# A change to a kernel

A Trainium2 kernel in raw Bass. Each change is traced through the code before it is run; then its result is given, and at the end why.

## The inputs

From the reference program:

~~~python
D_MODEL = 1024
BATCH = 1
SEQ = 256
DEPTH = 2
N_MEM = 256
BRANCH_WIDTH = 512
N_BRANCH = 3
MLA_HEADS = 8
MLA_NOPE = 64
MLA_ROPE = 32
MLA_QK = MLA_NOPE + MLA_ROPE
MLA_V = BRANCH_WIDTH // MLA_HEADS
Q_RANK = 384
KV_RANK = 256
ROPE_THETA = 10000.0
Q_BLOCK = 128
SG_CHUNK = 128
SG_GROUPS = 4
SG_WIDTH = BRANCH_WIDTH
X_HEADS = 4
X_HEAD_DIM = BRANCH_WIDTH // X_HEADS
D_FF = 2688
N_EXPERTS = 8
TOP_K = 2
D_FF_EXPERT = 3584
N_DENSE = (DEPTH + 1) // 2
N_MOE = DEPTH // 2
EPS = 1e-6
P_DQ = Q_RANK
P_DKV = KV_RANK
P_KR = MLA_ROPE
P_SG = 2 * SG_WIDTH
P_XQ = X_HEADS * X_HEAD_DIM
P_GATE = N_BRANCH * D_MODEL
P_TOTAL = P_DQ + P_DKV + P_KR + P_SG + P_XQ + P_GATE
SPLITS = [P_DQ, P_DQ + P_DKV, P_DQ + P_DKV + P_KR, P_DQ + P_DKV + P_KR + P_SG,
          P_DQ + P_DKV + P_KR + P_SG + P_XQ]
kernel_name = 'hybrid_mla_sgmlp_mem_moe_encoder'
~~~

The reference program's inputs, by name, type and shape:

~~~text
x: float32 [1, 256, 1024]
mem: float32 [1, 256, 1024]
positions: int32 [1, 256]
g_mix: float32 [2, 1024]
w_in: float32 [2, 1024, 5280]
g_q: float32 [2, 384]
g_kv: float32 [2, 256]
w_uq: float32 [2, 384, 768]
w_uk: float32 [2, 256, 512]
w_uv: float32 [2, 256, 512]
g_sg: float32 [2, 512]
w_s: float32 [2, 4, 128, 128]
b_s: float32 [2, 4, 128]
g_mem: float32 [1024]
w_mkv: float32 [2, 1024, 1024]
w_br: float32 [2, 3, 512, 1024]
b_gate: float32 [2, 3, 1024]
w_out: float32 [2, 1024, 1024]
g_ffn: float32 [2, 1024]
dense_w1: float32 [1, 1024, 2688]
dense_w3: float32 [1, 1024, 2688]
dense_w2: float32 [1, 2688, 1024]
w_router: float32 [1, 1024, 8]
moe_w1: float32 [1, 8, 1024, 3584]
moe_w3: float32 [1, 8, 1024, 3584]
moe_w2: float32 [1, 8, 3584, 1024]
g_final: float32 [1024]
~~~

## The kernel

This version passes the check below. Parts that the changes do not touch are left out, as marked.

~~~python
from contextlib import ExitStack
import numpy as np
import concourse.bass as bass
from concourse import mybir
F32 = mybir.dt.float32
F32R = mybir.dt.float32r
I32 = mybir.dt.int32
U32 = mybir.dt.uint32
ALU = mybir.AluOpType
ACT = mybir.ActivationFunctionType
AX_X = mybir.AxisListType.X
P = 128
CAP = 128
# ... lines 14 to 19 stand in the diff
EPS = 1e-6
TWO_PI = 6.283185307179586
# ... lines 22 to 24 left out
def plan_psum(depth, heads, x_heads, fcd, nblk):
    groups, used, turn = {}, [0] * 8, [0]
    def take(name, bank=None, among=(0, 1, 2, 3, 6, 7)):
        if bank is None:
            bank = among[turn[0] % len(among)]
# ... lines 30 to 39 stand in the diff
            take(("mv", l, t))
        for n in range(4):
            take(("nT", 3 * l + 1, n))
        for name in ("cq", "ckv", "sv", "su", "qx"):
            for t in range(2):
                take((name, l, t))
# ... lines 46 to 55 stand in the diff
            if step[0] != "O":
                take((step[0], l) + step[1:])
# ... lines 58 to 99 left out
def mixer_steps(heads, x_heads):
    steps = []
    fill = [(n, d) for n in (1, 2) for d in range(8)]
# ... lines 103 to 122 left out
def build(nc, x, mem, positions, g_mix, w_in, g_q, g_kv, w_uq, w_uk, w_uv, g_sg, w_s, b_s, g_mem,
          w_mkv, w_br, b_gate, w_out, g_ffn, dense_w1, dense_w3, dense_w2, w_router, moe_w1, moe_w3,
          moe_w2, g_final, out):
    DEPTH, D, PT = w_in.shape
    SEQ = x.shape[1]
    QR, KVR = g_q.shape[1], g_kv.shape[1]
    SG = g_sg.shape[1]
    G = w_s.shape[1]
    NBR, BW = w_br.shape[1], w_br.shape[2]
    NOPE, ROPE, H, XH = 64, 32, 8, 4
    QK = NOPE + ROPE
    FD, FE, NE = dense_w1.shape[2], moe_w1.shape[3], moe_w1.shape[1]
    T, KD = SEQ // P, D // P
    KB = BW // P
    FCD, FCM = FD // P, FE // P
    BD, BM = 2, 4
    ND, NM = -(-FCD // BD), FCM // BM
# ... lines 140 to 144 left out
    JOBS = NE * (-(-SEQ // CAP))
# ... lines 146 to 148 left out
    with ExitStack() as ctx:
        def sb(name, shape, dt=F32):
            return ctx.enter_context(nc.sbuf_tensor(name, shape, dt))
        def sem(name):
            return ctx.enter_context(nc.semaphore(name))
# ... lines 154 to 160 left out
        hn = sb("hn", [P, T, D])
        hT = [sb(f"hT_{i}", [P, KD, SEQ], F32R) for i in ("hi", "lo")]
        mT = [sb(f"mT_{i}", [P, KD, SEQ], F32R) for i in ("hi", "lo")]
        yT = [sb(f"yT_{i}", [P, 2, KB, SEQ], F32R) for i in ("hi", "lo")]
        cqkv = sb("cqkv", [P, T, QR + KVR + ROPE])
        cT = sb("cT", [P, 5, SEQ])
        sgv = sb("sgv", [P, T * SG])
        qxT = sb("qxT", [P, XH, SEQ])
        mkT = sb("mkT", [P, XH, SEQ])
        mv = sb("mv", [P, T, BW])
        pbuf = sb("pbuf", [P, T * D])
        ident = sb("ident", [P, P])
        lower = sb("lower", [P, P])
# ... lines 174 to 181 stand in the diff
        pos_f = sb("pos_f", [P, T])
        cos_t = sb("cos_t", [P, T, ROPE // 2])
        sin_t = sb("sin_t", [P, T, ROPE // 2])
        sumsq = sb("sumsq", [P, 12])
        rin = sb("rin", [P, 10])
# ... lines 187 to 193 left out
        wrt = sb("wrt", [P, KD, NE])
# ... lines 195 to 209 left out
        v_sb = scratch[:, 3072:3072 + T * BW].rearrange("p (t c) -> p t c", t=T)
# ... lines 211 to 220 left out
        sv = sgv[:, :].rearrange("p (t c) -> p t c", t=T)
        bs_row = hn[:, 0, 0:G * P]
        ws_raw = hn[:, 1, 0:G * P].rearrange("p (g j) -> p g j", g=G)
        wsT = hn[:, 1, G * P:].rearrange("p (g j) -> p g j", g=G)
        sig = cT[:, 0:2, :]
        ang = qxT[:, 0, 0:4 * T * ROPE // 2].rearrange("p (n t r) -> p n t r", n=4, t=T)
# ... lines 227 to 232 stand in the diff
        silu_m = junk.rearrange("p (n s) -> p n s", n=2)
# ... lines 234 to 248 stand in the diff
        ws_in = sem("ws_in")
        row_in = sem("row_in")
        pos_in = sem("pos_in")
        router_in = sem("router_in")
        gf_in = sem("gf_in")
        stored = sem("stored")
        raw_in = [sem(f"raw_in{i}") for i in range(RAW)]
        hi_ready = sem("hi_ready")
        lo_ready = sem("lo_ready")
        pool_step = sem("pool_step")
        consts = sem("consts")
# ... lines 260 to 268 left out
        vn_ready = sem("vn_ready")
# ... lines 270 to 276 left out
        silu_ready = sem("silu_ready")
        gap_ready = sem("gap_ready")
# ... lines 279 to 284 stand in the diff
        y_final = sem("y_final")
        def rows(w, c0, c1, r0=0, r1=None):
            r1 = w.shape[0] if r1 is None else r1
            return w[r0:r1, c0:c1].rearrange("(k p) c -> p k c", p=P)
        pieces, nth_piece = [], {}
        turn = 0
        def piece(key, slots, *parts, split=True, slot=None):
            nonlocal turn
            n_split = sum(1 for p in pieces if p[3] is not None)
            if slot is None:
                slot = turn % slots
                turn += 1
            nth_piece[key] = len(pieces)
            pieces.append((key, slot, parts, n_split if split else None))
        for l in range(DEPTH):
# ... lines 300 to 327 left out
            if l % 2 == 0:
                j = l // 2
                for b in range(ND + 1):
                    if b < ND:
                        z = min((b + 1) * BD * P, FD)
                        for name, w in (("w1", dense_w1), ("w3", dense_w3)):
                            piece((name, l, b), RAW, rows(w[j], b * BD * P, z))
                    if b:
# ... lines 336 to 341 stand in the diff
            if b:
                e_pieces += [("w2", b - 1, 0), ("w2", b - 1, 1)]
        e_pieces += [("w2", NM - 1, 0), ("w2", NM - 1, 1)]
# ... lines 345 to 351 stand in the diff
        def floats(n):
            return sum(src.shape[1] * src.shape[2] for src in pieces[n][2])
# ... lines 354 to 357 left out
        def full(eng, name, j=0):
            reached(eng, name, j)
            return banks[groups[name].bank]
        def read(eng, name, j=0):
            g = groups[name]
            eng.wait_ge(bank_free[g.bank], g.use + g.per * j)
        def free(ins, name):
            ins.then_inc(bank_free[groups[name].bank], 1)
# ... lines 366 to 373 left out
        def room(name, after=0):
            limit = marks[name][0] + after
            for m, n in enumerate(split_order):
                key, slot = pieces[n][:2]
                old = [("piece",) + pieces[split_order[m - SPLIT]][0]] if m >= SPLIT else []
                for q in range(n - 1, -1, -1):
                    if pieces[q][1] == slot:
                        if pieces[q][3] is None:
                            old.append(pieces[q][0])
                        break
                if slot >= MIX_RAW:
                    old.append(("o", key[1], T - 1))
                if any(marks[o][0] >= limit for o in old):
                    return m
# ... lines 388 to 407 stand in the diff
                           allow_small_or_imprecise_dtypes=True).then_inc(consts, 1)
            nc.gpsimd.iota(iota_e[:, :], pattern=[[1, NE]], base=0, channel_multiplier=0,
                           allow_small_or_imprecise_dtypes=True).then_inc(consts, 1)
            nc.gpsimd.memset(rank[:, :, :], -1.0).then_inc(consts, 1)
            nc.gpsimd.memset(comb[:, :, :], 0.0).then_inc(consts, 1)
        N_CONST = 6
        @block.tensor
        def _(pe):
            count, recording = 0, True
            def mark(ins, *names):
                nonlocal count
                count += 1
                ins.then_inc(products, 1)
                if recording:
                    for name in names:
                        marks[name] = [count, 0]
            def claim(name, j=0):
                g = groups[name]
                if g.use > 1:
                    pe.wait_ge(bank_free[g.bank], g.use - 1 + g.per * j)
                return banks[g.bank]
            def acc(bank, lhs, rhs, n):
                for k in range(n):
                    ins = nc.tensor.matmul(bank, lhs(k), rhs(k), start=(k == 0), stop=(k == n - 1))
                return ins
# ... lines 433 to 440 left out
            def weight(key, k):
                n = nth_piece[key]
                m = pieces[n][3]
                pe.wait_ge(lo_ready, m + 1)
                size = floats(n)
                return [w[:, m % SPLIT, 0:size].rearrange("p (k c) -> p k c", k=k) for w in (whi, wlo)]
            def raw_weight(key):
                n = nth_piece[key]
                raw_wait(pe, n)
                return raw[:, pieces[n][1], :]
# ... lines 451 to 459 stand in the diff
                    for t in range(T):
                        a = c * SEQ + t * P
                        ins = nc.tensor.transpose(b[:, a:a + P], src[:, t, tok(2 * n + c)], ident[:, :])
# ... lines 463 to 474 left out
            for l in range(DEPTH):
# ... lines 476 to 492 left out
                def transposed(name, src, norm=None):
                    for n in range(2):
                        w = weight((name, l, n), KD)
                        b = claim((name, l, n))
                        for c in range(2):
                            ins = acc3(b[:, c * SEQ:(c + 1) * SEQ], lambda a, k: w[a][:, k, tok(c)],
                                       lambda a, k: src[a][:, k, :], range(KD), True, True,
                                       None if n or c else norm)
# ... lines 501 to 506 stand in the diff
                token_major("cq", hT, 3 * l + 1)
                token_major("ckv", hT)
                token_major("sv", hT)
# ... lines 510 to 515 left out
                mark(ins, ("wsT", l))
                for t in range(T):
                    read(pe, ("ckv", l, t))
# ... lines 519 to 524 stand in the diff
                    w = raw_weight(("uq", l, n))[:, 0:3 * 384].rearrange("p (k c) -> p k c", k=3)
                    for t in range(T):
                        b = claim(("q", l, t, n))
# ... lines 528 to 530 left out
                for i, name in enumerate(("k", "v")):
                    for t in range(T):
# ... lines 533 to 545 stand in the diff
                    b = claim(name)
                    ins = acc3(b[:, 0:SEQ], lambda a, k: wg[a][:, k, tok(d % 2)], lambda a, k: hT[a][:, k, :],
                               range(KD), True, True)
# ... lines 549 to 561 left out
                for step in steps:
# ... lines 563 to 597 left out
                    elif kind in ("qT", "kT"):
# ... lines 599 to 601 left out
                        src = q_sb if kind == "qT" else k_sb
# ... lines 603 to 635 left out
                for n in range(2):
                    for k in range(2):
                        if n == 0:
                            pe.wait_ge(merged, KD * l + KD // 2 * (k + 1))
# ... lines 640 to 651 left out
                if l % 2 == 0:
                    def up(b_):
                        w1, w3 = weight(("w1", l, b_), KD), weight(("w3", l, b_), KD)
                        last = min(BD, FCD - b_ * BD) - 1
# ... lines 656 to 667 left out
                    def down(b_):
                        m = min(BD, FCD - b_ * BD)
                        w2 = weight(("w2", l, b_), m)
# ... lines 671 to 689 left out
            pe.wait_ge(router_in, 16)
# ... lines 691 to 699 left out
            pe.wait_ge(consts, N_CONST)
# ... lines 701 to 705 left out
            nc.tensor.matmul(b[:, 2 * NE:3 * NE], ones[:, :], mask[:, 0, :], start=True, stop=False)
            ins = nc.tensor.matmul(b[:, 2 * NE:3 * NE], ones[:, :], mask[:, 1, :], start=False, stop=True)
            mark(ins, ("rank", l))
# ... lines 709 to 716 stand in the diff
            def job(j):
                def e_weight(kind, b_, half):
                    i = e_at[kind, b_, half]
                    pe.wait_ge(lo_ready, E0 + i + 1 + PER_E * j)
# ... lines 721 to 735 left out
                def down(b_):
                    read(pe, ("eT", b_), j)
                    for half in range(2):
                        w = e_weight("w2", b_, half)
                        for n in range(2):
                            if b_ == 0 and half == 0:
                                claim(("ey", n), j)
                            last = b_ == NM - 1 and half == 1
# ... lines 744 to 751 left out
                for b_ in range(NM):
# ... lines 753 to 755 left out
                    up("w3", "e3", b_)
# ... lines 757 to 763 stand in the diff
                pe.wait_ge(sel_ready, j + 2)
# ... lines 765 to 768 left out
                read(pe, ("selT", 0), j)
                for n in range(2):
# ... lines 771 to 778 stand in the diff
                job(j)
# ... lines 780 to 788 left out
        def _(sp):
            last_in = {}
            def wait_slot(slot, scratch):
                if slot in last_in:
                    old = pieces[last_in[slot]]
                    if old[3] is None:
                        reached(sp, old[0])
                    else:
# ... lines 797 to 803 stand in the diff
                wait_slot(slot, key[1] if slot >= MIX_RAW and n_split is not None else None)
                offset = 0
                for src in parts:
                    chunks, width = src.shape[1], src.shape[2]
                    dst = raw[:, slot, offset:offset + chunks * width].rearrange("p (k c) -> p k c", k=chunks)
# ... lines 809 to 857 stand in the diff
                nonlocal n_hi
                for m in range(n_hi, m_end):
                    n = split_order[m]
                    raw_wait(act, n)
                    if m >= SPLIT:
                        reached(act, ("piece",) + pieces[split_order[m - SPLIT]][0])
                    nc.scalar.activation(whi[:, m % SPLIT, 0:floats(n)], raw[:, pieces[n][1], 0:floats(n)],
                                         ACT.Copy).then_inc(hi_ready, 1)
                n_hi = max(n_hi, m_end)
# ... lines 867 to 877 left out
            def norm_hi(i, dst, gain):
                for n in range(4):
                    b = full(act, ("nT", i, n))
                    for c in range(2):
                        k = 2 * n + c
                        ins = nc.scalar.activation(dst[0][:, k, :], b[:, c * SEQ:(c + 1) * SEQ], ACT.Copy,
                                                   scale=cols[:, gain + k:gain + k + 1])
                    ins.then_inc(hT_hi, 1)
# ... lines 886 to 898 stand in the diff
                        if l:
# ... lines 900 to 954 left out
                def unit_tanh(n, d):
# ... lines 956 to 962 left out
                    nc.scalar.activation(sig[:, u % 2, :], b[:, 0:SEQ], ACT.Tanh, scale=0.5,
                                         bias=half_gate[:, c:c + 1]).then_inc(tanh_ready, 1)
                own_squares()
                for step in steps:
# ... lines 967 to 987 left out
                    elif kind == "mo":
                        b = full(act, name)
                        nc.scalar.activation(yT[0][:, 1, step[1], :], b[:, 0:SEQ], ACT.Copy).then_inc(y_hi, 1)
# ... lines 991 to 997 left out
                for n in range(2):
                    hi_parts(room(("oT", l, n)))
                    b = full(act, ("oT", l, n))
                    nc.scalar.activation(yT[0][:, 0, 2 * n:2 * n + 2, :].rearrange("p h s -> p (h s)"), b[:, :],
                                         ACT.Copy).then_inc(y_hi, 1)
# ... lines 1003 to 1012 left out
                hi_parts(room(("out", l, 1, 1), 1))
# ... lines 1014 to 1020 stand in the diff
                            norm_hi(3 * l + 3, mT, c_of["mem"])
                        hi_parts(room(("up", l, c)))
# ... lines 1023 to 1028 stand in the diff
            def rows_T(name, n, j):
                b = full(act, name, j)
                for c in range(4):
                    ins = nc.scalar.activation(hselT[0][:, n, c * CAP:(c + 1) * CAP], b[:, c * CAP:(c + 1) * CAP],
                                               ACT.Copy, scale=cols[:, gain + 4 * n + c:gain + 4 * n + c + 1])
                ins.then_inc(rows_hi, 1)
# ... lines 1035 to 1041 stand in the diff
                        act.wait_ge(raw_in[i % RAW], 16 * (PER_E // RAW) * j + (e_base[i % RAW] + 16 * (i // RAW + 1)))
                        reached(act, ("e_piece",) + e_pieces[i - SPLIT], j if i >= SPLIT else j - 1)
                        nc.scalar.activation(whi[:, (E0 + i) % SPLIT, :], raw[:, i % RAW, :],
                                             ACT.Copy).then_inc(hi_ready, 1)
                    n_hi = max(n_hi, i_end)
                def hidden_hi(b_):
                    hi_parts(job_room(("eT", b_)))
                    b = full(act, ("eT", b_), j)
                    nc.scalar.activation(gated_m[0][:, b_ % 2, :], b[:, :], ACT.Copy).then_inc(g_hi, 1)
                for b_ in range(NM):
# ... lines 1052 to 1060 left out
                    else:
                        hi_parts(job_room(("selT", 0)))
# ... lines 1063 to 1075 stand in the diff
            overflow = act.value_load(more[0:1, 0:1], min_val=0, max_val=1)
            with act.If(overflow > 0):
# ... lines 1078 to 1083 left out
        def _(dve):
# ... lines 1085 to 1106 left out
            n_lo = 0
            def lo_parts(m_end):
                nonlocal n_lo
                for m in range(n_lo, m_end):
                    n = split_order[m]
                    size = floats(n)
                    dve.wait_ge(hi_ready, m + 1)
                    V.tensor_tensor(wlo[:, m % SPLIT, 0:size], raw[:, pieces[n][1], 0:size],
                                    whi[:, m % SPLIT, 0:size].bitcast(F32), ALU.subtract).then_inc(lo_ready, 1)
                n_lo = max(n_lo, m_end)
            def normalise(i, t):
                row_scale(i, t)
                V.tensor_scalar(hn[:, t, :], x_sb[:, t, :], rin[:, 6 + t:7 + t], None, ALU.mult).then_inc(hn_ready, 1)
            def normalise_memory():
                for t in range(T):
                    V.tensor_scalar(hn[:, t, :], hn[:, t, :], rin[:, 8 + t:9 + t], None, ALU.mult).then_inc(hn_ready, 1)
            def norm_lo(i, dst, gain):
                for n in range(4):
                    b = full(dve, ("nT", i, n))
                    dve.wait_ge(hT_hi, 4 * i + n + 1)
                    for c in range(2):
                        k = 2 * n + c
                        ins = V.scalar_tensor_tensor(out=dst[1][:, k, :], in0=b[:, c * SEQ:(c + 1) * SEQ],
# ... lines 1130 to 1146 stand in the diff
            for t in range(T):
                link(V.tensor_scalar(ang[:, 0, t, :], inv_freq[:, :], pos_f[:, t:t + 1], None, ALU.mult))
# ... lines 1149 to 1167 left out
            for l in range(DEPTH):
# ... lines 1169 to 1195 left out
                V.tensor_copy(nr[:, 0, 0:4], rin[:, 0:4]).then_inc(lat_inv, 1)
# ... lines 1197 to 1200 left out
                for t in range(T):
                    V.tensor_scalar(sv[:, t, :], sv[:, t, :], rin[:, 4 + t:5 + t], None,
                                    ALU.mult).then_inc(vn_ready, 1)
# ... lines 1204 to 1209 left out
                for n in range(3):
                    lo_parts(room(("cT", l, n)))
                    b = full(dve, ("cT", l, n))
                    for c in range(2 if n < 2 else 1):
                        k = 2 * n + c
# ... lines 1215 to 1224 stand in the diff
                for t in range(T):
                    lo_parts(room(("sg", l, t)))
# ... lines 1227 to 1233 left out
                for t in range(T):
                    read(dve, ("sg", l, t))
                    u = uT[:, :, t * P:(t + 1) * P]
# ... lines 1237 to 1242 stand in the diff
                    for t in range(T):
                        shape = [P, heads, h2]
# ... lines 1245 to 1259 left out
                def unit_merge(n, d):
# ... lines 1261 to 1273 left out
                    if n == 0:
                        link(V.tensor_copy(mT[0][:, d, :], mixT[:, d, :]))
                        V.tensor_tensor(mT[1][:, d, :], mixT[:, d, :], mT[0][:, d, :].bitcast(F32),
                                        ALU.subtract).then_inc(merged, 1)
                for step in steps:
# ... lines 1279 to 1282 left out
                    if kind in ("ms", "as"):
# ... lines 1284 to 1288 left out
                        V.tensor_scalar(nmax[:, nth % 2, :], rmax[:, nth % 2, :], -(XS if kind == "ms" else QS), None,
                                        ALU.mult).then_inc(max_ready, 1)
# ... lines 1291 to 1330 left out
                for n in range(2):
# ... lines 1332 to 1334 left out
                    part = [v[:, 0, 2 * n:2 * n + 2, :].rearrange("p h s -> p (h s)") for v in yT]
# ... lines 1336 to 1349 left out
                lo_parts(room(("out", l, 1, 1), 1))
                norm_lo(3 * l + 2, hT, c_of["ffn"] + l * KD)
# ... lines 1352 to 1358 stand in the diff
                            norm_lo(3 * l + 3, mT, c_of["mem"])
                        lo_parts(room(("up", l, c)))
                        dve.wait_ge(silu_ready, c + 1)
                        b = banks[groups["up", l, c].bank]
                        g = g32_d[:, c % 2, :]
                        part = [v[:, c // BD % 2, c % BD, :] for v in gated_d]
# ... lines 1365 to 1370 stand in the diff
            read(dve, ("logits", l))
            for t in range(T):
# ... lines 1373 to 1375 left out
            V.tensor_tensor(gap[:, 0, :], top_v[:, :, 1], top_v[:, :, 0], ALU.subtract).then_inc(gap_ready, 1)
            dve.wait_ge(consts, N_CONST)
# ... lines 1378 to 1403 left out
            V.tensor_scalar(more[:, :], most[:, 0:1], float(CAP), None, ALU.is_gt).then_inc(flag_ready, 1)
# ... lines 1405 to 1409 left out
            def rows_T(name, n, j, nth):
                b = full(dve, name, j)
                dve.wait_ge(rows_hi, nth)
                for c in range(4):
                    part = [v[:, n, c * CAP:(c + 1) * CAP] for v in hselT]
# ... lines 1415 to 1420 left out
            select(0)
# ... lines 1422 to 1428 stand in the diff
                        s = (E0 + i) % SPLIT
                        dve.wait_ge(hi_ready, PER_E * j + (E0 + i + 1))
                        V.tensor_tensor(wlo[:, s, :], raw[:, i % RAW, :], whi[:, s, :].bitcast(F32),
                                        ALU.subtract).then_inc(lo_ready, 1)
                    n_lo = max(n_lo, i_end)
                def hidden_lo(b_):
                    lo_parts(job_room(("eT", b_)))
                    b = full(dve, ("eT", b_), j)
                    dve.wait_ge(g_hi, NM * j + (b_ + 1))
                    free(V.tensor_tensor(gated_m[1][:, b_ % 2, :], b[:, :], gated_m[0][:, b_ % 2, :].bitcast(F32),
                                         ALU.subtract), ("eT", b_))
                for b_ in range(NM):
# ... lines 1441 to 1447 left out
                    if b_ == 1:
                        full(dve, ("selT", 0), j)
                        V.tensor_copy(cur[:, 0, :], rank[:, :, bass.ds(j + 1, 1)].rearrange("p t o -> p (t o)")).then_inc(cur_ready, 1)
# ... lines 1451 to 1463 stand in the diff
                        read(dve, name, j - 1)
                        b = full(dve, name, j)
# ... lines 1466 to 1471 stand in the diff
            overflow = dve.value_load(more[0:1, 0:1], min_val=0, max_val=1)
# ... lines 1473 to 1476 left out
            for t in range(T):
                row_scale(-1, t)
                V.scalar_tensor_tensor(out=hn[:, t, :], in0=x_sb[:, t, :], scalar=rin[:, 6 + t:7 + t], in1=gf_row,
                                       op0=ALU.mult, op1=ALU.mult).then_inc(y_final, 1)
# ... lines 1481 to 1495 left out
~~~

## The check

Each version is built for the chip and then run in the instruction-level simulator with its race detector on. The run must end, and the outputs must be finite and agree with the reference within bounds. A version can fail by a data race, a semaphore race, a deadlock, NaN or inf, wrong values, a read of memory that it has not written, or a refusal by the build. The simulator fills memory that was never written with NaN and refuses most reads of bytes that still belong to an earlier tile. The race detector takes semaphore waits and drains, with what follows from them, as order. Queue order serves between TensorE's matmuls and transposes, except in the row-tile case below; on another engine it does not order a compute instruction's write after an earlier compute instruction's read, whatever the distance. It also counts as data races, when nothing orders them, two engines on one PSUM bank and 32-partition quadrant, reads included; two matmuls from different row tiles of one tiling mode into one bank and quadrant; and two Pool instructions in which different Q7 cores both read or both write the same 16 partitions, the cores being counted from each operand's start partition. A wait on an engine's compute instruction covers its earlier compute instructions. Most reads of SBUF or PSUM bytes last written under another tensor's name are refused, padding included.

## Change 1, to the kernel above

~~~diff
--- before.py
+++ after.py
@@ -14,6 +14,7 @@
 RAW = 7
 MIX_RAW = 3
 SPLIT = 3
+EARLY = 2
 MEM_AT = 6
 SLOT = 2048
 HALF = 512
@@ -30,10 +31,11 @@
             turn[0] += 1
         used[bank] += 1
         groups[name] = Group(bank, used[bank])
+    take("mem_gain")
+    for n in range(4):
+        take(("nT", 0, n))
     take("vecs")
     for l in range(depth):
-        for n in range(4 if l == 0 else 0):
-            take(("nT", 3 * l, n))
         for n in range(2):
             take(("mk", l, n))
         for t in range(2):
@@ -46,10 +48,12 @@
         take(("wsT", l))
         for n in range(3):
             take(("cT", l, n))
+        for t in range(2):
+            take(("sg", l, t))
         for n in range(2):
             for t in range(2):
                 take(("q", l, t, n))
-        for name in ("k", "v", "sg"):
+        for name in ("k", "v"):
             for t in range(2):
                 take((name, l, t))
         for step in mixer_steps(heads, x_heads):
@@ -174,8 +178,8 @@
         ones = sb("ones", [P, P])
         iota_cap = sb("iota_cap", [P, CAP])
         iota_e = sb("iota_e", [P, NE])
-        n_vec = 2 * DEPTH * KD + KD + DEPTH * (3 + 2 + G) + DEPTH * NBR * KD
-        cols = sb("cols", [P, n_vec])
+        n_vec = 2 * DEPTH * KD + DEPTH * (3 + 2 + G) + DEPTH * NBR * KD
+        cols = sb("cols", [P, n_vec + KD])
         half_gate = sb("half_gate", [P, DEPTH * NBR * KD])
         inv_freq = sb("inv_freq", [P, ROPE // 2])
         pos_i = sb("pos_i", [P, T], I32)
@@ -227,6 +231,7 @@
         kr = cT[:, 2, 0:T * ROPE].rearrange("p (t o d) -> p t o d", t=T, o=1)
         gated_tmp = sgv[:, 0:2 * SEQ].rearrange("p (n s) -> p n s", n=2)
         vec_rows = sgv[0:n_vec, 0:P]
+        gain_rows = cqkv[0:KD, 0, 0:P]
         silu_d = junk.rearrange("p (n s) -> p n s", n=4)
         g32_d = pT_flat[:, 0:2 * SEQ].rearrange("p (n s) -> p n s", n=2)
         gated_d = [v[:, :, 0:BD, :] for v in yT]
@@ -234,15 +239,19 @@
         g32_m = pT_flat.rearrange("p (n s) -> p n s", n=2)
         gated_m = [v[:, :, 0:2, :].rearrange("p n a s -> p n (a s)") for v in yT]
         hselT = [v[:, :, 2:4, :].rearrange("p n a s -> p n (a s)") for v in yT]
-        y_sb = qxT[:, :, :].rearrange("p k s -> p (k s)")
-        sel = sgv[:, 0:T * CAP].rearrange("p (t s) -> p t s", t=T)
-        selT = sgv[:, T * CAP:2 * T * CAP].rearrange("p (t s) -> p t s", t=T)
+        hT_flat = [v[:, :, :].rearrange("p k s -> p (k s)") for v in hT]
+        y_part = [v[:, 0:D] for v in hT_flat]
+        sel = hT_flat[0][:, D:D + T * CAP].rearrange("p (t s) -> p t s", t=T)
+        selT = hT_flat[0][:, D + T * CAP:D + 2 * T * CAP].rearrange("p (t s) -> p t s", t=T)
+        hn_part = [v[:, :, :].rearrange("p k s -> p (k s)").rearrange("p (t c) -> p t c", t=T) for v in mT]
         gf_row = mkT[:, :, :].rearrange("p k s -> p (k s)")
         at, c_of = 0, {}
-        for name, n in (("mix", DEPTH * KD), ("ffn", DEPTH * KD), ("mem", KD), ("q", DEPTH * 3),
+        for name, n in (("mix", DEPTH * KD), ("ffn", DEPTH * KD), ("q", DEPTH * 3),
                         ("kv", DEPTH * 2), ("sg", DEPTH * G), ("gate", DEPTH * NBR * KD)):
             c_of[name] = at
             at += n
+        c_of["mem"] = n_vec
+        gain_in = sem("gain_in")
         vecs_in = sem("vecs_in")
         x_in = sem("x_in")
         mem_in = sem("mem_in")
@@ -279,6 +288,9 @@
         gap_exp = sem("gap_exp")
         mask_ready = sem("mask_ready")
         flag_ready = sem("flag_ready")
+        ey_hi = sem("ey_hi")
+        hn_hi = sem("hn_hi")
+        hn_lo = sem("hn_lo")
         y_hi = sem("y_hi")
         cur_ready = sem("cur_ready")
         sel_ready = sem("sel_ready")
@@ -336,6 +348,14 @@
                         piece(("w2", l, b - 1), RAW,
                               rows(dense_w2[j], 0, D, (b - 1) * BD * P, min(b * BD * P, FD)))
         E0 = sum(1 for p in pieces if p[3] is not None)
+        def e_source(kind, b, half, e, shift=0):
+            if kind == "w2":
+                r0 = (b * BM + half * BM // 2) * P
+                src = moe_w2[0, shift:, :, :][e, r0:r0 + BM // 2 * P, :]
+            else:
+                w = moe_w1 if kind == "w1" else moe_w3
+                src = w[0, shift:, :, :][e, half * D // 2:(half + 1) * D // 2, b * BM * P:(b + 1) * BM * P]
+            return src.rearrange("(k p) c -> p k c", p=P)
         e_pieces = []
         for b in range(NM):
             e_pieces += [("w1", b, 0), ("w1", b, 1), ("w3", b, 0), ("w3", b, 1)]
@@ -345,7 +365,9 @@
         PER_E = len(e_pieces)
         assert PER_E % RAW == 0 and PER_E % SPLIT == 0
         e_at = {key: i for i, key in enumerate(e_pieces)}
-        e_base = [16 * sum(len(p[2]) for p in pieces if p[1] == s) for s in range(RAW)]
+        for i in range(EARLY):
+            piece(("e", i), RAW, e_source(*e_pieces[i], 0))
+        e_base = [16 * sum(len(p[2]) for p in pieces if p[1] == s and p[0][0] != "e") for s in range(RAW)]
         def raw_wait(eng, n):
             s = pieces[n][1]
             eng.wait_ge(raw_in[s], 16 * sum(len(p[2]) for p in pieces[:n + 1] if p[1] == s))
@@ -388,20 +410,30 @@
             return len(split_order)
         def job_room(name, after=0):
             limit = marks[name][0] + after
-            return sum(1 for i in range(PER_E)
+            return sum(1 for i in range(PER_E + EARLY)
                        if i < SPLIT or marks[("e_piece",) + e_pieces[i - SPLIT]][0] < limit)
         block = ctx.enter_context(nc.Block())
         @block.gpsimd
         def _(pool):
-            n = 0
-            for tile, value in ((ident, 0.0), (lower, 1.0), (ones, 1.0)):
-                nc.gpsimd.memset(tile[:, :], value).then_inc(pool_step, 1)
+            nc.gpsimd.memset(ident[:, :], 0.0).then_inc(pool_step, 1)
+            pool.wait_ge(pool_step, 1)
+            nc.gpsimd.affine_select(out=ident[:, :], in_=ident[:, :], compare_op=ALU.not_equal, fill=1.0,
+                                    base=0, pattern=[[-1, P]], channel_multiplier=1).then_inc(consts, 1)
+            for name, v in (("mix", g_mix), ("ffn", g_ffn), ("q", g_q), ("kv", g_kv), ("sg", g_sg)):
+                n = v.shape[0] * v.shape[1] // P
+                pool.dma_start(vec_rows[c_of[name]:c_of[name] + n, :],
+                               v.rearrange("l (k p) -> (l k) p", p=P)).then_inc(vecs_in, 16)
+            pool.dma_start(vec_rows[c_of["gate"]:n_vec, :],
+                           b_gate.rearrange("l n (k p) -> (l n k) p", p=P)).then_inc(vecs_in, 16)
+            pool.dma_start(pos_i[:, :], positions[0].rearrange("(t p) -> p t", p=P),
+                           allow_slow_non_contiguous=True).then_inc(pos_in, 16)
+            pool.dma_start(wrt[:, :, :], w_router[0].rearrange("(k p) e -> p k e", p=P)).then_inc(router_in, 16)
+            for tile in (lower, ones):
+                nc.gpsimd.memset(tile[:, :], 1.0).then_inc(pool_step, 1)
             for i in range(ROPE // 2):
                 f = np.float32(1.0) / np.power(np.float32(10000.0), np.float32(2 * i) / np.float32(ROPE))
                 nc.gpsimd.memset(inv_freq[:, i:i + 1], float(f)).then_inc(pool_step, 1)
             pool.wait_ge(pool_step, 3)
-            nc.gpsimd.affine_select(out=ident[:, :], in_=ident[:, :], compare_op=ALU.not_equal, fill=1.0,
-                                    base=0, pattern=[[-1, P]], channel_multiplier=1).then_inc(consts, 1)
             nc.gpsimd.affine_select(out=lower[:, :], in_=lower[:, :], compare_op=ALU.is_gt, fill=0.0,
                                     base=0, pattern=[[1, P]], channel_multiplier=-1).then_inc(consts, 1)
             nc.gpsimd.iota(iota_cap[:, :], pattern=[[1, CAP]], base=0, channel_multiplier=0,
@@ -451,9 +483,9 @@
             def tok(t):
                 return slice(t * P, (t + 1) * P)
             pe.wait_ge(consts, 1)
-            pe.wait_ge(vecs_in, 16 * 7)
-            b = claim("vecs")
-            mark(nc.tensor.transpose(b[:, 0:n_vec], vec_rows, ident[0:n_vec, 0:n_vec]), "vecs")
+            pe.wait_ge(gain_in, 16)
+            b = claim("mem_gain")
+            mark(nc.tensor.transpose(b[:, 0:KD], gain_rows, ident[0:KD, 0:KD]), "mem_gain")
             def transpose_rows(name, src, n):
                 b = claim(name)
                 for c in range(min(2, src.shape[2] // P - 2 * n)):
@@ -501,6 +533,9 @@
                         mark(ins, (name, l, n), ("piece", name, l, n))
                 if l == 0:
                     transpose_norm(0)
+                    pe.wait_ge(vecs_in, 16 * 6)
+                    b = claim("vecs")
+                    mark(nc.tensor.transpose(b[:, 0:n_vec], vec_rows, ident[0:n_vec, 0:n_vec]), "vecs")
                 transposed("mk", mT, 3 * l)
                 token_major("mv", mT)
                 transpose_norm(3 * l + 1)
@@ -519,6 +554,13 @@
                     read(pe, ("cq", l, t))
                 for n in range(3):
                     transpose_rows(("cT", l, n), cqkv[:, :, 0:QR + KVR], n)
+                pe.wait_ge(vn_ready, T * (l + 1))
+                read(pe, ("wsT", l))
+                for t in range(T):
+                    b = claim(("sg", l, t))
+                    for g in range(G):
+                        ins = nc.tensor.matmul(b[:, tok(g)], sv[:, t, tok(g)], wsT[:, g, :], start=True, stop=True)
+                    mark(ins, ("sg", l, t))
                 for n in range(3):
                     read(pe, ("cT", l, n))
                 for n in range(2):
@@ -533,13 +575,6 @@
                         b = claim((name, l, t))
                         ins = acc(b[:, :], lambda k: cT[:, 3 + k, tok(t)], lambda k: w[:, 2 * i + k, :], 2)
                         mark(ins, (name, l, t), *([("ukv", l)] if i and t else []))
-                pe.wait_ge(vn_ready, T * (l + 1))
-                read(pe, ("wsT", l))
-                for t in range(T):
-                    b = claim(("sg", l, t))
-                    for g in range(G):
-                        ins = nc.tensor.matmul(b[:, tok(g)], sv[:, t, tok(g)], wsT[:, g, :], start=True, stop=True)
-                    mark(ins, ("sg", l, t))
                 def unit(n, d):
                     name = ("unit", l, n, d)
                     wg = weight(("gate", l, n, d // 2), KD)
@@ -709,8 +744,12 @@
             def gather(name, n, j):
                 b = claim(name, j)
                 for c in range(4):
-                    ins = acc(b[:, c * CAP:(c + 1) * CAP], lambda t: hn[:, t, tok(4 * n + c)], lambda t: sel[:, t, :], T)
+                    for t in range(T):
+                        for a in range(2):
+                            ins = nc.tensor.matmul(b[:, c * CAP:(c + 1) * CAP], hn_part[a][:, t, tok(4 * n + c)],
+                                                   sel[:, t, :], start=(t + a == 0), stop=(t + a == T))
                 mark(ins, name)
+            pe.wait_ge(hn_lo, T)
             pe.wait_ge(sel_ready, 1)
             for n in range(2):
                 gather(("gather0", l, n), n, 0)
@@ -757,7 +796,7 @@
                     if b_ == 0:
                         b = claim(("selT", 0), j)
                         for t in range(T):
-                            ins = nc.tensor.transpose(b[:, tok(t)], sel[:, t, :], ident[:, :])
+                            ins = nc.tensor.transpose(b[:, tok(t)], sel[:, t, :].bitcast(F32), ident[:, :])
                         mark(ins, ("selT", 0))
                     if b_:
                         down(b_ - 1)
@@ -771,8 +810,9 @@
                     read(pe, ("ey", n), j)
                     for t in range(T):
                         b = claim(("scatter", 2 * n + t), j)
-                        ins = nc.tensor.matmul(b[:, :], selT[:, t, :], y_sb[:, n * HALF:(n + 1) * HALF],
-                                               start=True, stop=True)
+                        for a in range(2):
+                            ins = nc.tensor.matmul(b[:, :], selT[:, t, :], y_part[a][:, n * HALF:(n + 1) * HALF],
+                                                   start=(a == 0), stop=(a == 1))
                         mark(ins, ("scatter", 2 * n + t))
             before, names = count, set(marks)
             with pe.Fori(0, NE) as j:
@@ -797,7 +837,8 @@
                         sp.wait_ge(lo_ready, old[3] + 1)
                 if scratch is not None:
                     read(sp, ("o", scratch, T - 1))
-            sp.dma_start(hn[:, :, :], mem[0].rearrange("(t p) c -> p t c", p=P)).then_inc(mem_in, 16)
+            for t in range(T):
+                sp.dma_start(hn[:, t, :], mem[0, t * P:(t + 1) * P, :]).then_inc(mem_in, 16)
             for n, (key, slot, parts, n_split) in enumerate(pieces):
                 if n == MIX_RAW:
                     sp.dma_start(x_sb[:, :, :], x[0].rearrange("(t p) c -> p t c", p=P)).then_inc(x_in, 16)
@@ -809,49 +850,34 @@
                     sp.dma_start(dst, src).then_inc(raw_in[slot], 16)
                     offset += chunks * width
                 last_in[slot] = n
-            def job_loads(j, e, first_job):
-                for i, (kind, b, half) in enumerate(e_pieces):
+            def job_loads(j, e, last):
+                for i in range(EARLY, PER_E + EARLY):
                     slot = i % RAW
-                    if first_job and i < RAW:
-                        wait_slot(slot, DEPTH - 1 if slot >= MIX_RAW else None)
+                    sp.wait_ge(lo_ready, E0 + i - RAW + 1 + PER_E * j)
+                    if i < PER_E:
+                        src = e_source(*e_pieces[i], e)
                     else:
-                        sp.wait_ge(lo_ready, E0 + i - RAW + 1 + PER_E * j)
-                    if kind == "w2":
-                        r0 = (b * BM + half * BM // 2) * P
-                        src = moe_w2[0, e, r0:r0 + BM // 2 * P, :]
-                    else:
-                        src = (moe_w1 if kind == "w1" else moe_w3)[0, e, half * D // 2:(half + 1) * D // 2,
-                                                                  b * BM * P:(b + 1) * BM * P]
-                    src = src.rearrange("(k p) c -> p k c", p=P)
+                        src = e_source(*e_pieces[i - PER_E], 0 if last else e, 0 if last else 1)
                     dst = raw[:, slot, :].rearrange("p (k c) -> p k c", k=src.shape[1])
                     sp.dma_start(dst, src).then_inc(raw_in[slot], 16)
-            job_loads(0, 0, True)
-            with sp.Fori(1, NE) as e:
+            with sp.Fori(0, NE - 1) as e:
                 job_loads(e, e, False)
+            job_loads(NE - 1, NE - 1, True)
             read(sp, ("nT", 3 * DEPTH - 1, 3))
             sp.dma_start(gf_row, g_final.partition_broadcast(P)).then_inc(gf_in, 16)
             sp.wait_ge(flag_ready, 1)
             overflow = sp.value_load(more[0:1, 0:1], min_val=0, max_val=1)
             with sp.If(overflow > 0):
-                with sp.Fori(0, JOBS - NE) as e:
+                with sp.Fori(0, NE - 1) as e:
                     job_loads(e + NE, e, False)
+                job_loads(JOBS - 1, NE - 1, True)
             for t in range(T):
                 sp.wait_ge(y_final, t + 1)
                 sp.dma_start(out[0, t * P:(t + 1) * P, :], hn[:, t, :]).then_inc(stored, 16)
             sp.wait_ge(stored, 16 * T)
         @block.scalar
         def _(act):
-            act.dma_start(vec_rows[c_of["mem"]:c_of["mem"] + KD, :],
-                          g_mem.rearrange("(k p) -> k p", p=P)).then_inc(vecs_in, 16)
-            for name, v in (("mix", g_mix), ("ffn", g_ffn), ("q", g_q), ("kv", g_kv), ("sg", g_sg)):
-                n = v.shape[0] * v.shape[1] // P
-                act.dma_start(vec_rows[c_of[name]:c_of[name] + n, :],
-                              v.rearrange("l (k p) -> (l k) p", p=P)).then_inc(vecs_in, 16)
-            act.dma_start(vec_rows[c_of["gate"]:n_vec, :],
-                          b_gate.rearrange("l n (k p) -> (l n k) p", p=P)).then_inc(vecs_in, 16)
-            act.dma_start(pos_i[:, :], positions[0].rearrange("(t p) -> p t", p=P),
-                          allow_slow_non_contiguous=True).then_inc(pos_in, 16)
-            act.dma_start(wrt[:, :, :], w_router[0].rearrange("(k p) e -> p k e", p=P)).then_inc(router_in, 16)
+            act.dma_start(gain_rows, g_mem.rearrange("(k p) -> k p", p=P)).then_inc(gain_in, 16)
             n_sq = 0
             n_hi = 0
             def hi_parts(m_end):
@@ -886,13 +912,14 @@
             n_unit = 0
             for l in range(DEPTH):
                 if l == 0:
-                    act.wait_ge(mem_in, 16)
                     for t in range(T):
+                        act.wait_ge(mem_in, 16 * (t + 1))
                         square(hn[:, t, :], D, 10 + t)
-                    read(act, "vecs")
+                    read(act, "mem_gain")
                     hi_parts(2)
                     norm_hi(0, mT, c_of["mem"])
                     hi_parts(SPLIT)
+                    read(act, "vecs")
                     act.wait_ge(x_in, 16)
                 for n in range(2):
                     for t in range(T):
@@ -1014,7 +1041,8 @@
                 norm_hi(3 * l + 2, hT, c_of["ffn"] + l * KD)
                 own_squares()
                 if l % 2 == 0:
-                    act.dma_start(hn[:, :, :], mem[0].rearrange("(t p) c -> p t c", p=P)).then_inc(mem_in, 16)
+                    for t in range(T):
+                        act.dma_start(hn[:, t, :], mem[0, t * P:(t + 1) * P, :]).then_inc(mem_in, 16)
                     for c in range(FCD):
                         if c == MEM_AT:
                             hi_parts(room(("nT", 3 * l + 3, 0)))
@@ -1023,6 +1051,8 @@
                         b = full(act, ("up", l, c))
                         nc.scalar.activation(silu_d[:, c % 4, :], b[:, 0:SEQ], ACT.Silu).then_inc(silu_ready, 1)
                     hi_parts(room(("y", l, 3), 1))
+            for t in range(T):
+                nc.scalar.activation(hn_part[0][:, t, :], hn[:, t, :], ACT.Copy).then_inc(hn_hi, 1)
             act.wait_ge(gap_ready, 1)
             nc.scalar.activation(gap[:, 1, :], gap[:, 0, :], ACT.Exp).then_inc(gap_exp, 1)
             gain = c_of["ffn"] + (DEPTH - 1) * KD
@@ -1035,7 +1065,7 @@
             for n in range(2):
                 rows_T(("gather0", DEPTH - 1, n), n, 0)
             def expert(j):
-                n_hi = 0
+                n_hi = EARLY
                 def hi_parts(i_end):
                     nonlocal n_hi
                     for i in range(n_hi, i_end):
@@ -1063,13 +1093,14 @@
                         b = full(act, ("selT", 0), j)
                         free(nc.scalar.activation(selT.rearrange("p t s -> p (t s)"), b[:, 0:T * P],
                                                   ACT.Copy), ("selT", 0))
-                for n in range(2):
-                    hi_parts(job_room(("gather", n)))
+                hidden_hi(NM - 1)
+                for n in range(2):
                     rows_T(("gather", n), n, j)
-                hidden_hi(NM - 1)
-                hi_parts(PER_E)
-                b = full(act, ("ey", 0), j)
-                free(nc.scalar.activation(y_sb[:, 0:HALF], b[:, :], ACT.Copy), ("ey", 0))
+                hi_parts(job_room(("ey", 0)))
+                for n in range(2):
+                    b = full(act, ("ey", n), j)
+                    nc.scalar.activation(y_part[0][:, n * HALF:(n + 1) * HALF], b[:, :], ACT.Copy).then_inc(ey_hi, 1)
+                hi_parts(PER_E + EARLY)
             with act.Fori(0, NE) as j:
                 expert(j)
             act.wait_ge(flag_ready, 1)
@@ -1130,17 +1161,20 @@
                                                      scalar=cols[:, gain + k:gain + k + 1],
                                                      in1=dst[0][:, k, :].bitcast(F32), op0=ALU.mult, op1=ALU.subtract)
                     free(ins, ("nT", i, n))
-            b = full(dve, "vecs")
-            V.tensor_copy(cols[:, :], b[:, 0:n_vec])
-            free(V.tensor_scalar(half_gate[:, :], b[:, c_of["gate"]:n_vec], 0.5, None, ALU.mult), "vecs")
-            read(dve, "vecs")
+            b = full(dve, "mem_gain")
+            free(V.tensor_copy(cols[:, n_vec:], b[:, 0:KD]), "mem_gain")
+            read(dve, "mem_gain")
             dve.wait_ge(squares, N_SQ[0])
             means(8, 10, sumsq[:, 10:12], D)
             inv_sqrt(8, 10)
             normalise_memory()
             lo_parts(2)
             norm_lo(0, mT, c_of["mem"])
+            b = full(dve, "vecs")
+            V.tensor_copy(cols[:, 0:n_vec], b[:, 0:n_vec])
+            free(V.tensor_scalar(half_gate[:, :], b[:, c_of["gate"]:n_vec], 0.5, None, ALU.mult), "vecs")
             lo_parts(SPLIT)
+            read(dve, "vecs")
             dve.wait_ge(pos_in, 16)
             dve.wait_ge(pool_step, 3 + ROPE // 2)
             link(V.tensor_copy(pos_f[:, :], pos_i[:, :]))
@@ -1215,10 +1249,6 @@
                         g = c_of["q"] + l * 3 + k if k < 3 else c_of["kv"] + l * 2 + k - 3
                         ins = V.tensor_scalar(cT[:, k, :], b[:, c * SEQ:(c + 1) * SEQ], cols[:, g:g + 1], None, ALU.mult)
                     free(ins, ("cT", l, n))
-                for t in range(T):
-                    lo_parts(room(("v", l, t)))
-                    b = full(dve, ("v", l, t))
-                    free(V.tensor_scalar(v_sb[:, t, :], b[:, :], rin[:, 2 + t:3 + t], None, ALU.mult), ("v", l, t))
                 dve.wait_ge(row_in, 16 * (l + 1))
                 for n in range(2):
                     read(dve, ("su", l, n))
@@ -1237,6 +1267,10 @@
                     link(V.tensor_tensor(u, u, mixed[:, t, :].rearrange("p (g i) -> p g i", g=G), ALU.mult))
                 link(V.tensor_copy(yT[0][:, 0, :, :], uT))
                 V.tensor_tensor(yT[1][:, 0, :, :], uT, yT[0][:, 0, :, :].bitcast(F32), ALU.subtract).then_inc(yb_ready, 1)
+                for t in range(T):
+                    lo_parts(room(("v", l, t)))
+                    b = full(dve, ("v", l, t))
+                    free(V.tensor_scalar(v_sb[:, t, :], b[:, :], rin[:, 2 + t:3 + t], None, ALU.mult), ("v", l, t))
                 def rotate(dst, src, heads, ready):
                     h2 = ROPE // 2
                     tmp = sgv[:, :].rearrange("p (n t h r) -> p n t h r", n=4, t=T, h=H)[:, :, :, 0:heads, :]
@@ -1352,7 +1386,7 @@
                 if l % 2 == 0:
                     for c in range(FCD):
                         if c == MEM_AT - 2:
-                            dve.wait_ge(mem_in, 32)
+                            dve.wait_ge(mem_in, 16 * 2 * T)
                             normalise_memory()
                         if c == MEM_AT:
                             lo_parts(room(("nT", 3 * l + 3, 0)))
@@ -1365,6 +1399,10 @@
                         link(V.tensor_tensor(g, silu_d[:, c % 4, :], b[:, SEQ:2 * SEQ], ALU.mult))
                         link(V.tensor_copy(part[0], g))
                         free(V.tensor_tensor(part[1], g, part[0].bitcast(F32), ALU.subtract), ("up", l, c))
+            for t in range(T):
+                dve.wait_ge(hn_hi, t + 1)
+                V.tensor_tensor(hn_part[1][:, t, :], hn[:, t, :], hn_part[0][:, t, :].bitcast(F32),
+                                ALU.subtract).then_inc(hn_lo, 1)
             l = DEPTH - 1
             b = full(dve, ("logits", l))
             free(V.tensor_copy(logits[:, :, :].rearrange("p t e -> p (t e)"), b[:, 0:T * NE]), ("logits", l))
@@ -1422,7 +1460,7 @@
             for n in range(2):
                 rows_T(("gather0", l, n), n, 0, n + 1)
             def expert(j):
-                n_lo = 0
+                n_lo = EARLY
                 def lo_parts(i_end):
                     nonlocal n_lo
                     for i in range(n_lo, i_end):
@@ -1451,13 +1489,16 @@
                         V.tensor_copy(cur[:, 1, :], comb[:, :, bass.ds(j, 1)].rearrange("p t o -> p (t o)")).then_inc(cur_ready, 1)
                         dve.wait_ge(cur_ready, 2 * j + 3)
                         select(j + 1)
-                for n in range(2):
-                    lo_parts(job_room(("gather", n)))
+                hidden_lo(NM - 1)
+                for n in range(2):
                     rows_T(("gather", n), n, j, 2 * j + (n + 3))
-                hidden_lo(NM - 1)
-                lo_parts(PER_E)
-                b = full(dve, ("ey", 1), j)
-                free(V.tensor_copy(y_sb[:, HALF:D], b[:, :]), ("ey", 1))
+                lo_parts(job_room(("ey", 0)))
+                for n in range(2):
+                    b = full(dve, ("ey", n), j)
+                    dve.wait_ge(ey_hi, 2 * j + (n + 1))
+                    part = [v[:, n * HALF:(n + 1) * HALF] for v in y_part]
+                    free(V.tensor_tensor(part[1], b[:, :], part[0].bitcast(F32), ALU.subtract), ("ey", n))
+                lo_parts(job_room(("scatter", 0)))
                 for n in range(2):
                     for t in range(T):
                         name = ("scatter", 2 * n + t)
@@ -1466,6 +1507,7 @@
                         xs = x_sb[:, t, n * HALF:(n + 1) * HALF]
                         free(V.scalar_tensor_tensor(out=xs, in0=b[:, :], scalar=cur[:, 1, t:t + 1], in1=xs,
                                                     op0=ALU.mult, op1=ALU.add), name)
+                lo_parts(PER_E + EARLY)
             with dve.Fori(0, NE) as j:
                 expert(j)
             dve.wait_ge(flag_ready, 1)
~~~

### Trace

**Step 1. Hunk list.**
- `EARLY = 2`; `plan_psum`: `mem_gain` first, `vecs` after nT(0), `sg` before `q`.
- `cols` becomes n_vec + KD wide; `gain_rows` is in `cqkv`.
- `y_part`, `sel` and `selT` move to `hT`; `hn_part` is in `mT`. New semaphores: `gain_in`, `ey_hi`, `hn_hi`, `hn_lo`.
- `e_source`; two "e" pieces join `pieces`; `e_base` skips them; `job_room` runs to PER_E + EARLY.
- Pool: ident first, then vector, position and router DMAs, then the remaining memsets.
- PE: `mem_gain` and `vecs` transposes, `sg` earlier, split `gather` and scatter.
- SP and ACT: memory loaded by T DMAs each; `job_loads` rewritten.
- ACT/DVE: per-t waits, `hn_part`, expert tail, `v` after `sg`.

**Step 2. Vectors.** n_vec = 32 + 2·9 + 48 = 98, so `cols` is 106 wide and `c_of["mem"]` = 98. `V.tensor_copy(cols[:, n_vec:], b[:, 0:KD])` writes 98..105 and the later copy 0..97. Both come from PSUM as DVE reads, which is legal. `vec_rows` receives five loop DMAs and one gate DMA, and `pe.wait_ge(vecs_in, 16 * 6)` demands all 96. `gain_rows` has one DMA and one wait of 16. Every row is written before its transpose, and both waits are totals, so partial arrivals cannot satisfy them.

**Step 3. Pool constants.** pool_step: ident 1, lower 2, ones 3, inv_freq 4..19. The affine_select on ident waits for 1, and the lower one for 3. DVE waits for 3 + 16 = 19, which is the total. `consts` is incremented first by ident, then five more times, giving N_CONST 6. PE's wait for consts 1 is met by ident, the first incrementing instruction on Pool. This closes.

**Step 4. Memory load.** Before, one DMA raised `mem_in` by 16 and ACT waited for 16. Now SP issues, for t = 0 and 1,
`sp.dma_start(hn[:, t, :], mem[0, t * P:(t + 1) * P, :]).then_inc(mem_in, 16)`
with no wait between them. ACT does
`act.wait_ge(mem_in, 16 * (t + 1))` then `square(hn[:, t, :], D, 10 + t)`.
Question: does 16 mean that t = 0 has landed? The two DMAs are in flight together on one semaphore. Each is a 128-partition transfer, so up to 16 engines each add 1. The Trainium skill's DMA page states that completion is not FIFO per issuing engine, and that a shared count can be filled by the later DMA's early engine completions. A value of 16 can be ten increments from DMA 0 and six from DMA 1, so `square(hn[:, 0, :])` may read rows not landed. Nothing else on ACT precedes that read: the only DMA-related line before it is `act.dma_start(gain_rows, ...)`. The wait for 32 at t = 1 is a total and sound; the wait for 16 at t = 0 is one that different increments can meet. This one stays open as a fault.

**Step 5. Second load.** At l = 0 ACT issues two more DMAs on `mem_in`. ACT already waited for 32, so the count starts settled. DVE's `dve.wait_ge(mem_in, 16 * 2 * T)` = 64 is the total. Here the shared semaphore is harmless.

**Step 6. Early pieces.** The indices in `job_loads` run 2..PER_E+1. Slots are `i % RAW`, and since PER_E % 7 == 0, i = PER_E is slot 0 again. `hi_parts` begins at EARLY, and each job makes PER_E increments of `lo_ready`, so `E0 + i + 1 + PER_E*j` holds for j = 0, 3 and 7. Tail sources are `e_source(..., e, 1)` for e ≤ 6, inside the eight experts, and expert 0 after the last. `job_room` reaches `e_pieces[PER_E - 2]`, in range. The two "e" pieces are placed at `turn % RAW`, which has to be 0 and 1 to agree with `raw[:, i % RAW, :]`; the value of `turn` depends on lines 300 to 327, which are left out. The same lines decide whether `lo_ready >= E0 + i - RAW + 1` covers slots 2..6 in the first trip, where `wait_slot` used to. No verdict rests on either.

**Step 7. Buffers in hT.** `hT_flat` has 8·256 = 2048 columns: y_part 0..1023, sel 1024..1279, selT 1280..1535. Layer 1's `hT` is written by ACT and DVE in `norm_hi`/`norm_lo`. ACT's first `y_part[0]` write follows `full(act, ("ey", n), j)`, a PE product later in PE order than any earlier hT matmul. `select(0)` stands after `full(dve, ("logits", l))`, likewise. The body of `select` is left out. Matmul operands are both F32R, and the transpose uses `sel[:, t, :].bitcast(F32)` beside an F32 ident, so dtypes agree.

**Step 8. hn_part.** ACT rounds `hn` into mT[0] and DVE stores the remainder in mT[1] after `hn_hi` t + 1. PE waits for `hn_lo` T, which follows both. The earlier mT reads by PE precede the nT(3l+2) products that ACT consumed in `norm_hi(3 * l + 2, ...)`. In `gather` the flags are start at t + a = 0 and stop at t + a = 2, so four matmuls form one group per 128-column slice, and each slice finishes before the next starts.

**Step 9. Expert tail.** ACT copies ey n into `y_part[0]` and raises `ey_hi`; DVE waits for 2j + n + 1, subtracts and frees the bank once. For j = 0 the values are 1 and 2, for j = 7 they are 15 and 16. ACT and DVE never read one ey bank together, since DVE reads n after ACT finished n. PE's `read(pe, ("ey", n), j)` then covers both halves of y_part. The next job's ACT write waits for an ey product whose claim needs the freed bank, so DVE's read of `y_part[0]` precedes it.

**Step 10. sg before q.** PE waits for `vn_ready` T*(l+1), which DVE issues before its cT loop, so no cycle arises. `v_sb` is now written after `sg`; PE makes sg first and v later, matching DVE's order.

**Step 11. Weighing.** The fault certain from the printed lines is in step 4, at the very start of the run: a threshold of 16 on a semaphore fed by two unordered DMAs. Its consequence could also be described as a data race on `hn[:, 0, :]`, but the wait itself is what is ambiguous, so a semaphore race should be reported first. The slot question of step 6 is later and undecided. The forecast is a failure by semaphore race on `mem_in`.

Verdict before the run: it fails with a semaphore race (chance of passing: 20 in 100).

### Result

The version failed with a semaphore race.

~~~text
SemaphoreRace: Activation (I-8045) waits for semaphore $112 mem_in >= 16, which can be met by SP (I-7030) (incremented it to 16) and also by SP (I-7031) (incremented it to 32): on hardware the wait may pass after either.
~~~

## Trying a fix

Step 4 found this fault: I-8045 is the t = 0 wait for 16 on `mem_in`; I-7030 and I-7031 are SP's two loads of `hn`. Each half needs its own semaphore, which keeps the split load; step 5's second load and its DVE wait must follow.

~~~diff
--- before.py
+++ after.py
@@ -255,5 +255,5 @@
         vecs_in = sem("vecs_in")
         x_in = sem("x_in")
-        mem_in = sem("mem_in")
+        mem_in = [sem(f"mem_in{t}") for t in range(T)]
         ws_in = sem("ws_in")
         row_in = sem("row_in")
@@ -839,5 +839,5 @@
                     read(sp, ("o", scratch, T - 1))
             for t in range(T):
-                sp.dma_start(hn[:, t, :], mem[0, t * P:(t + 1) * P, :]).then_inc(mem_in, 16)
+                sp.dma_start(hn[:, t, :], mem[0, t * P:(t + 1) * P, :]).then_inc(mem_in[t], 16)
             for n, (key, slot, parts, n_split) in enumerate(pieces):
                 if n == MIX_RAW:
@@ -914,5 +914,5 @@
                 if l == 0:
                     for t in range(T):
-                        act.wait_ge(mem_in, 16 * (t + 1))
+                        act.wait_ge(mem_in[t], 16)
                         square(hn[:, t, :], D, 10 + t)
                     read(act, "mem_gain")
@@ -1043,5 +1043,5 @@
                 if l % 2 == 0:
                     for t in range(T):
-                        act.dma_start(hn[:, t, :], mem[0, t * P:(t + 1) * P, :]).then_inc(mem_in, 16)
+                        act.dma_start(hn[:, t, :], mem[0, t * P:(t + 1) * P, :]).then_inc(mem_in[t], 16)
                     for c in range(FCD):
                         if c == MEM_AT:
@@ -1387,5 +1387,6 @@
                     for c in range(FCD):
                         if c == MEM_AT - 2:
-                            dve.wait_ge(mem_in, 16 * 2 * T)
+                            for t in range(T):
+                                dve.wait_ge(mem_in[t], 32)
                             normalise_memory()
                         if c == MEM_AT:
~~~

Each semaphore now gets 16 from its SP load, which ACT waits for, and 16 from the second load, which ACT issues after that wait. DVE's 32 on each is a total, so no increment can stand in for another. One semaphore more is used. A left-out use of `mem_in` would break the build, though none is likely. The slots of the two early pieces, which step 6 left open, are the larger risk. Chance of passing: 80 in 100.

The patched version passed the check.

The run bears out the cause and the patch, though the patched version was not run on a chip. It cures the fault: each first wait now counts one load, with no added order between the two. It gives up only one more semaphore and keeps the split load. The early pieces, a risk that the forecast rested on left-out lines, stopped nothing in this run. No hunk was tested alone.

## Why change 1 failed

For a wait for at least a count that DMA increments are to meet, as here, an increment that it did not count is safe only if it is ordered after the wait or after the increments that were counted. The two first loads have neither order. The Trainium skill's DMA page agrees: completion is not FIFO per issuing engine. Before the change one DMA loaded all of `hn`, so its 16 was a full count. On a chip `square` could sum rows not yet landed: that page reports stale partitions on trn2 from such sharing.

The trace in hindsight. The forecast was right. Step 4 decided it, and its sample split of ten plus six does reach the threshold; step 11 carried this to the right semaphore and kind of failure. The counts hold on recount: n_vec 32 + 18 + 48 = 98, `vecs_in` 96, `consts` 6, `pool_step` 19, and 64 in all on the shared `mem_in` after the second load. Step 6 left the slots of the two "e" pieces open on left-out lines; the patched version leaves those pieces as they were and passed, so they held in that run. Steps 7, 8 and 10 rest partly on left-out bodies. The trace named no second fault, and the run showed none.

To carry over. When one DMA is split into several that are in flight together, check each wait on their common semaphore: a threshold below their total does not show which transfer landed. A partial wait needs either a semaphore per transfer, or the increments that it does not count ordered after the wait or after those that it counts.
